# A change to a kernel

A Trainium2 kernel in Tile for eight cores. Each change is traced through the code before it is run; then its result is given, and at the end why.

## The inputs

From the reference program:

~~~python
D_MODEL = 2048
BATCH = 1
SEQ = 1024
DEPTH = 1
HEAD_DIM = 64
N_HEADS_DIL = 12
DIL_PATTERNS = ((128, 1), (512, 4), (2048, 16))
DIL_BLOCK = 128
N_HEADS_GLA = 4
GLA_DK = 128
GLA_DV = 256
GLA_GATE_RANK = 16
GLA_TAU = 16.0
GLA_CHUNK = 64
N_HEADS_MEM = 4
MEM_LEN = 256
REL_BUCKETS = 32
REL_MAX_DIST = 2048
EPS = 1e-6
NEG_INF = -1e30
D_DIL = N_HEADS_DIL * HEAD_DIM
D_GLA_K = N_HEADS_GLA * GLA_DK
D_GLA_V = N_HEADS_GLA * GLA_DV
D_MEM = N_HEADS_MEM * HEAD_DIM
D_MIX = D_DIL + D_GLA_V + D_MEM
IN_SIZES = (D_DIL, D_DIL, D_DIL,
            D_GLA_K, D_GLA_K, D_GLA_V,
            GLA_GATE_RANK,
            D_MEM,
            D_MIX)
D_IN_PROJ = sum(IN_SIZES)
IN_SPLIT_IDX = tuple(int(i) for i in np.cumsum(IN_SIZES)[:-1])
kernel_name = "hybrid_dilated_gla_memory_block"
_drawn_inputs = setup_float32
def setup_float32(seed: int = 0) -> dict:
    key = jax.random.key(0)
    ks = jax.random.split(key, 12)
    nrm = lambda k, shape, s: jax.random.normal(k, shape, jnp.float32) * s
    return {
        "x": nrm(ks[0], (BATCH, SEQ, D_MODEL), 1.0),
        "mem": nrm(ks[1], (BATCH, MEM_LEN, D_MODEL), 1.0),
        "norm_pre_w": 1.0 + nrm(ks[2], (DEPTH, D_MODEL), 0.02),
        "w_in": nrm(ks[3], (DEPTH, D_MODEL, D_IN_PROJ), D_MODEL ** -0.5),
        "rel_bias": nrm(ks[4], (REL_BUCKETS, N_HEADS_DIL), 0.1),
        "w_gla_gate2": nrm(ks[5], (DEPTH, GLA_GATE_RANK, D_GLA_K), GLA_GATE_RANK ** -0.5),
        "b_gla_gate": nrm(ks[6], (DEPTH, D_GLA_K), 0.1),
        "gla_norm_w": 1.0 + nrm(ks[7], (DEPTH, GLA_DV), 0.02),
        "mem_norm_w": 1.0 + nrm(ks[8], (DEPTH, D_MODEL), 0.02),
        "w_mem_kv": nrm(ks[9], (DEPTH, D_MODEL, 2 * D_MEM), D_MODEL ** -0.5),
        "w_out": nrm(ks[10], (DEPTH, D_MIX, D_MODEL), D_MIX ** -0.5),
        "norm_post_w": 1.0 + nrm(ks[11], (DEPTH, D_MODEL), 0.02),
    }
def setup_float32(seed=0):
    import zlib
    import numpy as np
    out = dict(_drawn_inputs(seed))
    spreads = {}
    factors = {'rel_bias': 6.885, 'gla_norm_w': 4.005, 'mem_norm_w': 8.0, 'norm_post_w': 4.111}
    for name, (base, spread) in spreads.items():
        noise = np.random.default_rng([zlib.crc32(name.encode()), seed]).standard_normal(out[name].shape)
        drawn = base * np.exp(spread * noise) if base else spread * noise
        out[name] = __import__('jax').numpy.asarray(drawn.astype(out[name].dtype))
    for name, factor in factors.items():
        out[name] = (out[name] * factor).astype(out[name].dtype)
    return out
def setup_inputs():
    return {k: jnp.asarray(v).astype(jnp.bfloat16) for k, v in setup_float32(0).items()}
~~~

## The kernel

This version passes the check below. Parts that the changes do not touch are left out, as marked.

~~~python
import itertools
import math
import ml_dtypes
import numpy as np
from concourse import bass, mybir
from concourse.libnrt import (
    TRN2_NUM_CORES_PER_NODE,
    PhysicalAddress,
    get_dma_mask_from_physical,
    logical_to_physical_core_id,
)
from concourse.kernels.custom_comms.operand import DstId, remote_transfer
BF16 = mybir.dt.bfloat16
F32 = mybir.dt.float32
AF = mybir.ActivationFunctionType
ALU = mybir.AluOpType
AX = mybir.AxisListType
POOL = mybir.EngineType.Pool
EPS = 1e-6
NEG = -1e30
NH = 3
def input_shard_spec():
    grp = ("core_a", "core_b")
    return {
        "x": (None, "hbm", None),
        "mem": (None, "hbm", None),
        "rel_bias": (None, grp),
        "w_gla_gate2": (None, None, grp),
        "b_gla_gate": (None, grp),
    }
def bucket(dist):
    n = np.maximum(dist, 1).astype(np.float32)
    large = 16 + (
        np.log(n / np.float32(16)) / np.float32(math.log(2048 / 16)) * np.float32(16)
    ).astype(np.int32)
    large = np.minimum(large, 31)
    return np.where(dist < 16, dist, large)
# ... lines 38 to 55 left out
def phys_of(node):
    return [
        logical_to_physical_core_id(lg, node, trn_type="TRN2")
        for lg in range(TRN2_NUM_CORES_PER_NODE)
    ]
def transfer(arm, rank, mask, sem, src, dst):
    lg = arm.logical - arm.logical % 8 + rank
    base = arm.pa.phys - arm.pa.phys % TRN2_NUM_CORES_PER_NODE
# ... lines 64 to 72 left out
        src=src,
        dst=dst,
    )
def legal_mask(arm, rank):
    lg = arm.logical - arm.logical % 8 + rank
    phys = logical_to_physical_core_id(lg % TRN2_NUM_CORES_PER_NODE, arm.node_id_4 & 1, trn_type="TRN2")
    return get_dma_mask_from_physical(arm.pa.phys % TRN2_NUM_CORES_PER_NODE, phys)
def spread(arm, ranks):
    masks, taken = {}, 0
    for k in sorted(ranks, key=lambda k: bin(legal_mask(arm, k)).count("1")):
        free = legal_mask(arm, k) & ~taken
        per = 8 if bin(legal_mask(arm, k)).count("1") == 16 else 4
        mine = [e for e in range(16) if free >> e & 1][:per]
        assert len(mine) == per
        masks[k] = sum(1 << e for e in mine)
        taken |= masks[k]
    return masks
class Plan:
    def __init__(self, banks):
        self.steps, self.banks, self.ahead = {}, banks, 0.0
    def add(self, name, eng, cost, fn, needs=(), bank=None, frees=None, idle=False):
        assert name not in self.steps
        for n in needs:
            assert n in self.steps, (name, n)
        self.steps[name] = dict(name=name, eng=eng, cost=cost, fn=fn, needs=list(needs), bank=bank, frees=frees, idle=idle, ahead=self.ahead)
# ... lines 98 to 137 left out
def kernel(tc, ins, outs):
    nc = tc.nc
    out = outs[0]
    V, S, T, G = nc.vector, nc.scalar, nc.tensor, nc.gpsimd
# ... lines 142 to 165 left out
    ):
        def acc(name, shape=(128, 512), dt=F32):
            return accp.tile(list(shape), dt, name=name, tag="acc")
        turn = itertools.count()
        def tmp(shape, dt, name, bank=None):
            return tmpp.tile(shape, dt, name=name, tag=f"tmp{next(turn) % 5 if bank is None else bank}")
        vpre = sb.tile([16, 128], BF16, name="vpre", tag="th", bufs=2)
# ... lines 173 to 175 left out
        ident = sb.tile([128, 128], BF16, name="ident")
        vecs = sb.tile([35, 128], BF16, name="vecs")
# ... lines 178 to 182 left out
        rb = sb.tile([32, 3], BF16, name="rb")
        gd(out=rb[:], in_=ins["rel_bias"][:, :])
        tab = sb.tile([35, 768], BF16, name="tab", tag="rden0")
        gd(out=tab[:], in_=tab_d[:, :])
        W = w_in[0].rearrange("(k q) c -> q k c", q=128)
        WM = w_mem[0].rearrange("(k q) c -> q k c", q=128)
        Wk = sb.tile([128, 16, 320], BF16, name="Wk", tag="A0")
        Wq = sb.tile([128, 16, 320], BF16, name="Wq", tag="A1")
        Wv = sb.tile([128, 16, 512], BF16, name="Wv", tag="w16")
        Wqk = sb.tile([128, 16, 256], BF16, name="Wqk", tag="Wqk")
        Wg = sb.tile([128, 16, 576], BF16, name="Wg")
        Wm = sb.tile([128, 16, 128], BF16, name="Wm", tag="row", bufs=5)
        xr = [sb.tile([128, 2048], BF16, name=f"xr{t}", tag="row", bufs=5) for t in range(4)]
        def load_v(k0):
            ks = slice(k0, k0 + 8)
            d(out=Wv[:, ks, 0:256], in_=W[:, ks, ds(3328 + 256 * p, 256)])
            d(out=Wv[:, ks, 256:512], in_=W[:, ks, ds(1536 + 192 * p, 256)])
        def load_x(t):
            w = 1024 if t == 0 else 2048
            for c0 in range(0, 2048, w):
                d(out=xr[t][:, c0 : c0 + w], in_=x[0, 128 * t : 128 * t + 128, c0 : c0 + w])
# ... lines 204 to 214 left out
        eps = sb.tile([128, 1], F32, name="eps")
        V.memset(eps[:], EPS)
        onesm = sb.tile([128, 512], BF16, name="onesm")
        G.memset(onesm[:], 1.0)
        reset = sb.tile([128, 512], BF16, name="reset")
        G.memset(reset[:], 1.0)
        G.memset(reset[:, 0:512:64], 0.0)
        vrow = sb.tile([128, 4, 384], BF16, name="vrow")
        vph = sb.tile([128, 4, 384], BF16, name="vph")
        G.memset(vrow[:], 1.0)
        G.memset(vph[:], 1.0)
        mvx = sb.tile([128, 2, 128], BF16, name="mvx")
        G.memset(mvx[:], 1.0)
        nvec = sb.tile([128, 35], F32, name="nvec")
        nwb = sb.tile([128, 16], BF16, name="nwb")
        mwb = sb.tile([128, 16], BF16, name="mwb")
        npre = sb.tile([128, 16], F32, name="npre")
        bg = nvec[:, 34:35]
        def columns():
            vp = tmp([128, 35], BF16, "vp")
            T.transpose(vp[:], vecs[:], ident[0:35, 0:35])
            V.tensor_copy(out=nvec[:], in_=vp[:])
            V.tensor_copy(out=mwb[:], in_=nvec[:, 16:32])
        def pre_columns():
            vp = tmp([128, 16], BF16, "vpp")
            T.transpose(vp[:], vpre[:], ident[0:16, 0:16])
            V.tensor_copy(out=npre[:], in_=vp[:])
            V.tensor_copy(out=nwb[:], in_=vp[:])
        rbx = sb.tile([35, 3, 32], BF16, name="rbx")
        G.memset(rbx[:], 1.0)
        bsrc = sb.tile([96, 2, 384], F32, name="bsrc", tag="st")
        bias1 = sb.tile([128, 3, 256], F32, name="bias1")
        bias23 = sb.tile([128, 3, 256], F32, name="bias23")
        def bias_tiles():
# ... lines 249 to 257 left out
            bd = nc.dram_tensor("bias_scratch", [96, pitch], F32, kind="Internal")
# ... lines 259 to 264 left out
        cst = sb.tile([128, 640], BF16, name="cst")
# ... lines 266 to 268 left out
        rt = sb.tile([128, 2], F32, name="rt")
        d(out=rt[:], in_=rt_d[ds(pid, 1), :, :].rearrange("o q c -> (o q) c"))
        g2w = sb.tile([16, 128], BF16, name="g2w")
        gd(out=g2w[:], in_=ins["w_gla_gate2"][0])
        mr = sb.tile([128, 2048], BF16, name="mr", tag="row", bufs=5)
# ... lines 274 to 278 left out
        def stats_tiles(tag):
            ss = sb.tile([128, 4], F32, name=f"ss_{tag}")
            ja = sb.tile([128, 1024], BF16, name=f"ja_{tag}", tag="PT", bufs=2)
            jv = sb.tile([128, 1024], BF16, name=f"jv_{tag}", tag="PT", bufs=2)
            rstds[tag] = sb.tile([128, 2], F32, name=f"rstd_{tag}")
            return ss, ja, jv, rstds[tag]
        def square_v(jv, row, ss, c, lo, hi):
            V.tensor_tensor_reduce(
                out=jv[:, 0 : hi - lo], in0=row[:, lo:hi], in1=row[:, lo:hi], scale=1.0, scalar=0.0,
                op0=ALU.mult, op1=ALU.add, accum_out=ss[:, c : c + 1],
            )
        def square_s(ja, row, ss, c, lo, hi):
            S.activation(out=ja[:, 0 : hi - lo], in_=row[:, lo:hi], func=AF.Square, accum_out=ss[:, c : c + 1])
        def rsqrt(rstd, ss):
            S.activation(out=rstd[:, 1:2], in_=ss[:, 0:1], func=AF.Ln, scale=1.0 / 2048, bias=rstd[:, 0:1])
            S.activation(out=rstd[:, 1:2], in_=rstd[:, 1:2], func=AF.Exp, scale=-0.5)
        def rest_of(rstd, ss):
            V.tensor_scalar(out=rstd[:, 0:1], in0=ss[:, 1:2], scalar1=1.0 / 2048, scalar2=EPS, op0=ALU.mult, op1=ALU.add)
        def stats(row, tag):
            ss, ja, jv, rstd = stats_tiles(tag)
            square_s(ja, row, ss, 0, 0, 1024)
            square_v(jv, row, ss, 1, 1024, 2048)
            rest_of(rstd, ss)
            rsqrt(rstd, ss)
        def stats_first(row, tag):
            ss, ja, jv, rstd = stats_tiles(tag)
            for h0 in (0, 1024):
                square_s(ja[:, h0 // 2 : h0 // 2 + 512], row, ss, h0 // 512, h0, h0 + 512)
                square_v(jv[:, h0 // 2 : h0 // 2 + 512], row, ss, h0 // 512 + 1, h0 + 512, h0 + 1024)
            V.tensor_reduce(out=ss[:, 0:1], in_=ss[:], axis=AX.X, op=ALU.add)
            S.activation(out=rstd[:, 1:2], in_=ss[:, 0:1], func=AF.Ln, scale=1.0 / 2048, bias=eps[:])
            S.activation(out=rstd[:, 1:2], in_=rstd[:, 1:2], func=AF.Exp, scale=-0.5)
        def scale(row, tag):
            rstd = rstds[tag]
            for c0 in (0, 1024):
                V.tensor_scalar(
                    out=row[:, c0 : c0 + 1024], in0=row[:, c0 : c0 + 1024], scalar1=rstd[:, 1:2], scalar2=None, op0=ALU.mult
                )
        xT = sb.tile([128, 16, 512], BF16, name="xT")
# ... lines 318 to 331 left out
        def xrest(t):
            for i in range(8):
                S.activation(
                    out=xT[:, 8 + i, 128 * t : 128 * t + 128], in_=xps[t][:, i, :], func=AF.Copy, scale=npre[:, 8 + i : 9 + i]
                )
        gv = sb.tile([128, 4, 256], BF16, name="gv")
        kglr = sb.tile([128, 512], BF16, name="kglr")
        k12 = sb.tile([128, 512], BF16, name="k12")
        qz = [sb.tile([128, 512], BF16, name=f"qz{h}") for h in range(4)]
        qb = [sb.tile([128, 512], BF16, name=f"qb{h}") for h in range(3)]
        HP = (slice(64, 128), slice(0, 64), slice(64, 128), slice(0, 64))
        NHP = (slice(0, 64), slice(64, 128), slice(0, 64), slice(64, 128))
# ... lines 344 to 347 left out
        krz = sb.tile([128, 2, 4, 128], BF16, name="krz")
        G.memset(krz[64:128, 0], 0.0)
        G.memset(krz[0:64, 1], 0.0)
        rk12 = sb.tile([128, 512], BF16, name="rk12")
        rk0 = sb.tile([128, 512], BF16, name="rk0")
        rvph = sb.tile([128, 4, 384], BF16, name="rvph")
        rvl = sb.tile([128, 384], BF16, name="rvl")
        rst = sb.tile([128, 256], BF16, name="rst")
        mkvs, rmkv = (sb.tile([128, 128], BF16, name=n) for n in ("mkvs", "rmkv"))
        def mm(o, l, r, k):
            T.matmul(o, l, r, start=(k == 0), stop=(k == 15))
        def full(W_, c0, name):
            ps = acc(name)
            for k in range(16):
                mm(ps[:], W_[:, k, c0 : c0 + 128], xT[:, k, :], k)
            return ps
        jobs, due = [], []
        def job(W_, c0, name, done):
            ps = []
            def step(k):
                if k == 0:
                    ps.append(acc(name))
                mm(ps[0][:], W_[:, k, c0 : c0 + 128], xT[:, k, :], k)
                if k == 15:
                    done(ps[0])
            jobs.extend((step, k) for k in range(16))
        def later(n, fn):
            due.append([n, fn])
        def tick():
            for e in due:
                e[0] -= 1
            for e in [e for e in due if e[0] <= 0]:
                due.remove(e)
                e[1]()
        def fill(n):
            for _ in range(n):
                if jobs:
                    step, k = jobs.pop(0)
                    step(k)
                tick()
        def ph(ap, c):
            return ap[:, c:512:4]
        mg = sb.tile([128, 2, 512], BF16, name="mg")
        md = sb.tile([128, 2, 512], BF16, name="md")
        on = [sb.tile([128, 512], BF16, name=f"on{i}") for i in range(2)]
        vbs = {}
        def vpart(t, k0, k1, c0=0, c1=448):
            if t not in vbs:
                vbs[t] = acc(f"v{t}")
            for k in range(k0, k1):
                T.matmul(
                    vbs[t][:, c0:c1], xT[:, k, 128 * t : 128 * t + 128], Wv[:, k, c0:c1],
                    start=(k == 0 and c0 == 0), stop=(k == 15 and c1 == 448), skip_group_check=True,
                )
        def vout(t):
            vb = vbs[t]
            V.tensor_copy(out=vrow[:, t, 64:192], in_=vb[:, 256:384])
            V.tensor_copy(out=vrow[:, t, 320:384], in_=vb[:, 384:448])
            last = S.copy(out=gv[:, t, :], in_=vb[:, 0:256])
            d(out=vph[32 * t : 32 * t + 32, :, 64:192], in_=vrow[:, t, 64:192])
            d(out=vph[32 * t : 32 * t + 32, :, 320:384], in_=vrow[:, t, 320:384])
            return last
        states = sb.tile([128, 8, 256], BF16, name="states")
# ... lines 411 to 417 left out
        def pair_send(sem, items):
            for arm in tc.SwitchCoreId([POOL], n=128):
                mate = (arm.logical % 8) ^ 1
                cc.remote_dma_fused([transfer(arm, mate, m, cc.sems[sem], a, b) for m, a, b in items])
            cc.wait_inc(cc.sems[sem], 16, acquire=[b for _, _, b in items])
        ENG = {mybir.EngineType.PE, mybir.EngineType.DVE, mybir.EngineType.Activation, mybir.EngineType.Pool}
        order = tc.manual_schedule(engines=ENG)
        order.__enter__()
        warm = sb.tile([128, 512], BF16, name="warm", tag="th", bufs=2)
        V.memset(warm[:], 0.5)
        wp = tmp([128, 512], F32, "wp")
        def warm_up(n):
            for _ in range(n):
                T.matmul(wp[:], warm[:, 0:128], warm[:], start=True, stop=True)
# ... lines 432 to 472 left out
        wo = sb.tile([128, 16, 512], BF16, name="wo", tag="w16")
        memT = sb.tile([128, 16, 128], BF16, name="memT", tag="row", bufs=5)
        def gf(name):
            return sb.tile([128, 512], F32, name=name, tag="gf", bufs=4)
        def keys0(ps):
            S.copy(out=kglr[:], in_=ps[:])
        def keys12(ps):
            nonlocal key_copy
            key_copy = V.tensor_copy(out=k12[:], in_=ps[:])
            pair_send(0, [(0x00FF, k12[:], rk12[:]), (0xFF00, kglr[:], rk0[:])])
        key_copy = None
        kt, qt, qf = (sb.tile([128, 512], BF16, name=n) for n in ("kt", "qt", "qf"))
# ... lines 485 to 491 left out
        def held(after=None, **kw):
            ld = d(**kw)
            tc.add_manual_dep(
                ld.ins, (after or key_copy).ins.name,
                mybir.DependencyInfo(mybir.DependencyClass.Sync, mybir.DependencyReason.DATA),
                reason="keys first",
            )
# ... lines 499 to 503 left out
        def mem_rows(g):
            pt = tmp([128, 8, 128], BF16, f"mtp{g}")
            for i in range(8):
                k = 8 * g + i
                T.transpose(pt[:, i, :], mr[:, 128 * k : 128 * k + 128], ident[:])
            V.tensor_tensor(
                out=memT[:, 8 * g : 8 * g + 8, :], in0=pt[:], in1=mwb[:, 8 * g : 8 * g + 8].unsqueeze(2).to_broadcast([128, 8, 128]), op=ALU.mult
            )
# ... lines 512 to 516 left out
        S.activation(out=az[:], in_=zp[:], func=AF.Abs, bias=bg)
        V.tensor_scalar(out=la[:], in0=zp[:], scalar1=bg, scalar2=0.0, op0=ALU.add, op1=ALU.min)
        fill(3)
        S.activation(out=az[:], in_=az[:], func=AF.Exp, scale=-1.0)
        S.activation(out=az[:], in_=az[:], func=AF.Ln, bias=1.0)
# ... lines 522 to 531 left out
        wpost = sb.tile([128, 512], BF16, name="wpost")
        held(out=wpost[:], in_=ins["norm_post_w"][0:1, ds(512 * p, 512)].to_broadcast([128, 512]))
        V.tensor_tensor_scan(out=cf[:], data0=onesm[:], data1=la[:], initial=0.0, op0=ALU.mult, op1=ALU.add)
        eb, enb, ef = (sb.tile([128, 512], BF16, name=n) for n in ("eb", "enb", "ef"))
        dec = sb.tile([128, 8], F32, name="dec")
        S.activation(out=enb[:], in_=cb[:], func=AF.Exp, scale=-1.0 / 16)
        S.activation(out=eb[:], in_=cb[:], func=AF.Exp, scale=1.0 / 16)
        S.activation(out=dec[:], in_=cb[:, 63:512:64], func=AF.Exp, scale=1.0 / 16)
        S.activation(out=ef[:], in_=cf[:], func=AF.Exp, scale=1.0 / 16)
        bias1m = sb.tile([128, 3, 256], F32, name="bias1m")
# ... lines 542 to 553 left out
        xres = sb.tile([128, 4, 512], BF16, name="xres", tag="row", bufs=5)
# ... lines 555 to 558 left out
        def bank_tile(name, shape, dt, fn):
            def go_(bank):
                t_[name] = tmp(shape, dt, name, bank)
                fn(t_[name])
            return go_
        fills, evacs = [], []
        def project(name, W_, c0, evac, cols=None, shared=False):
            w = cols or slice(0, 512)
            n = w.stop - w.start
            for k in range(0, 16, 512 // n):
                def step(k=k):
                    if k == 0 and not shared:
                        t_[name] = acc(name, (128, n))
                    for i in range(k, k + 512 // n):
                        mm(t_[name][:], W_[:, i, c0 : c0 + 128], xT[:, i, w], i)
# ... lines 574 to 580 left out
        def q_evac(h, bank, prev):
            add(f"qz{h}", "ACT", 0.48, lambda: S.activation(out=qz[h][HP[h], :], in_=t_[bank][HP[h], :], func=AF.Copy, scale=0.125), prev)
            if h < 3:
                add(f"qb{h}", "DVE", 0.35, lambda: V.tensor_copy(
                    out=qb[h][HP[h], :].rearrange("q (b c j) -> q b j c", b=4, c=4),
                    in_=qz[h][HP[h], :].rearrange("q (b j c) -> q b j c", b=4, c=4),
                ), [f"qz{h}"])
        def ev_t2(last):
            q_evac(0, "t2", [last])
            q_evac(3, "t2", [last])
            evacs.append(["qz0", "qz3"])
        def ev_gq(last):
            add("qt", "DVE", 0.6, lambda: V.scalar_tensor_tensor(out=qt[:], in0=t_["gq"][:], scalar=dks, in1=eb[:], op0=ALU.mult, op1=ALU.mult), [last])
            add("qf", "DVE", 0.6, lambda: V.scalar_tensor_tensor(out=qf[:], in0=t_["gq"][:], scalar=dks, in1=ef[:], op0=ALU.mult, op1=ALU.mult), [last])
            evacs.append(["qt", "qf"])
        def ev_t0(last):
            q_evac(1, "t0", [last])
            q_evac(2, "t0", [last])
            evacs.append(["qz1", "qz2"])
        def ev_gk(last):
            add("kt", "DVE", 0.6, lambda: V.tensor_tensor(out=kt[:], in0=t_["gk"][:], in1=enb[:], op=ALU.mult), [last])
            evacs.append(["kt"])
        for q in range(4):
            def mkv_(q=q):
                for k in range(4 * q, 4 * q + 4):
                    mm(t_["mkv"][:], Wm[:, k, :], memT[:, k, :], k)
# ... lines 607 to 613 left out
        def mvp_(t):
            T.transpose(t[:, 0, :], mkvs[64:128, :], ident[64:128, 64:128])
            T.transpose(t[:, 1, :], rmkv[64:128, :], ident[64:128, 64:128])
# ... lines 617 to 620 left out
        def kr_(t):
            for i in range(4):
                T.transpose(t[:, 128 * i : 128 * i + 128], kt[:, 128 * i : 128 * i + 128], ident[:])
# ... lines 624 to 627 left out
        for n in range(8):
            t, hf = divmod(n, 2)
            if hf == 0:
                def up_(u, t=t):
                    for i in range(2):
                        T.matmul(u[:, i, :], krz[:, i, t, :], gv[:, t, :], start=True, stop=True, skip_group_check=True)
                add(f"u{t}", "PE", 0.27, bank_tile(f"u{t}", [128, 2, 256], F32, up_), ["kz0", "kz1"], bank=f"u{t}")
            def tn_(n=n, t=t, hf=hf):
                tn = tns[n] = sb.tile([128, 256], F32, name=f"tn{n}", tag=f"tn{n % 3}")
                u = t_[f"u{t}"][:, hf, :]
                if n == 0:
                    V.tensor_copy(out=tn[:], in_=u)
                else:
                    V.scalar_tensor_tensor(out=tn[:], in0=tns[n - 1][:], scalar=dec[:, n - 1 : n], in1=u, op0=ALU.mult, op1=ALU.add)
            add(f"tn{n}", "DVE", 0.4, tn_, [f"u{t}"] + ([f"tn{n - 1}"] if n else []) + ([f"st{n - 3}"] if n > 2 else []), frees=f"u{t}" if hf else None)
            add(f"st{n}", "ACT", 0.4, lambda n=n: S.activation(out=states[:, n, :], in_=tns[n][:], func=AF.Copy, scale=dec[:, n : n + 1]), [f"tn{n}"])
        def send_states():
            pair_send(2, [(0xFFFF, states[:, 7, :], rst[:])])
            e1.__exit__(None, None, None)
        add("sends", "POOL", 0.3, send_states, ["st7", "sendm"])
        rr = sb.tile([128, 2, 3, 2, 512], BF16, name="rr", tag="st")
        rd, rg = rr[:, 0], rr[:, 1]
        ssr = sb.tile([128, 2, 4, 2], F32, name="ssr")
        e2 = sent = None
        def enter():
            nonlocal e2, cc, sent
            e2 = tc.collective(replica_groups=[list(range(8))], shared_outs=[rr[:], ssr[:, 0, 1:4], x21[:], x31[:]], sems=11, alternate_barrier_sems=True)
            cc = e2.__enter__()
            sent = cc.sems[8]
        def near(arm, rank):
            lm = legal_mask(arm, rank)
            me = arm.logical % 8
            return [e for e in range(16) if lm >> e & 1][(8 * (me // 2 % 2) if bin(lm).count("1") == 16 else 0):][:8]
        def put(sem, pairs, acquire, count, senders=range(8), last=False, wait=True, split=(8,)):
            for arm in tc.SwitchCoreId([POOL], n=512):
                me = arm.logical % 8
                pp_, r = divmod(me, 2)
                if me == 0:
                    if wait:
                        cc.wait_inc(cc.sems[sem], count, acquire=acquire)
                    continue
                if me not in senders:
                    continue
                taken = near(arm, 0)
                masks = [sum(1 << e for e in taken[sum(split[:k]) : sum(split[: k + 1])]) for k in range(len(pairs))]
                cc.remote_dma_fused([
                    transfer(arm, 0, m, cc.sems[sem], src, dst(pp_, r)) for m, (src, dst) in zip(masks, pairs)
                ], local_sem=sent)
                cc.wait_inc(sent, sum(split), acquire_for_writing=[src for src, _ in pairs], block_collective=last)
        fin3 = [sb.tile([128, 4, 512], BF16, name=f"fin3{r}", tag="row", bufs=5) for r in range(2)]
        x21, x31 = (sb.tile([128, 4, 512], BF16, name=f"x{t}1", tag="row", bufs=5) for t in (2, 3))
        sm2, sm3 = (sb.tile([128, 2, 4, 3], F32, name=f"sm{t}") for t in (2, 3))
# ... lines 680 to 682 left out
        for i, z in enumerate((*fin3, sm3, sm2), 2):
            add(f"zero{i}", "POOL", 1.9, lambda z=z: G.memset(z[:], 0.0), ["enter"])
        add("sendx", "POOL", 0.6, lambda: put(
            10, [(xres[:, 2, :], lambda q, r: x21[:, q, :]), (xres[:, 3, :], lambda q, r: x31[:, q, :])],
            [x21[:], x31[:]], 32, senders=(1, 3, 5, 7), split=(4, 4),
        ), ["enter"])
        add("rst", "WIRE", 2.3, lambda: None, ["sends"])
        rstm = sb.tile([128, 256], BF16, name="rstm")
        add("rstm", "DVE", 0.2, lambda: V.tensor_scalar(out=rstm[:], in0=rst[:], scalar1=rt[:, 0:1], scalar2=None, op0=ALU.mult), ["rst"])
        def quad_send(sem, src, dst, acquire):
            for arm in tc.SwitchCoreId([POOL], n=512):
                me = arm.logical % 8
                peers = {j: 2 * ((me // 2) ^ j) + me % 2 for j in (1, 2, 3)}
                masks = spread(arm, peers.values())
                cc.remote_dma_fused([
                    transfer(arm, k, masks[k], cc.sems[sem], src, dst(j)) for j, k in peers.items()
                ], local_sem=sent)
                cc.wait_inc(sent, sum(bin(m).count("1") for m in masks.values()), acquire_for_writing=[src])
            cc.wait_inc(cc.sems[sem], 16, acquire=acquire)
        project("t2", Wq, 0, ev_t2)
        project("gq", Wqk, 128, ev_gq)
        project("t0", Wq, 128, ev_t0)
        def finish(name, bank, olo, mi, val, slot, before=()):
            ov, dv = slice(olo, olo + 64), slice(64 - olo, 128 - olo)
            def ln():
                t_["rd" + name] = sb.tile([128, 512], F32, name=f"rd_{name}", tag="rden" + slot)
                S.activation(out=t_["rd" + name][ov, :], in_=t_[bank][dv, :], func=AF.Ln)
            rd_ = lambda: t_["rd" + name][ov, :]
            add("rl" + name, "ACT", 0.48, ln, [val, *before])
            add("re" + name, "ACT", 0.52, lambda: S.activation(out=rd_(), in_=rd_(), func=AF.Exp, scale=-1.0), ["rl" + name])
            add("on" + name, "DVE", 0.6, lambda: V.tensor_tensor(out=on[mi][ov, :], in0=t_[bank][ov, :], in1=rd_(), op=ALU.mult), ["re" + name], frees=bank)
        def head(h):
            kh, rkh = (kglr, rk0) if h == 0 else (k12, rk12)
            L = M = Mn = J = P = PT = None
            reds = []
            for pi, pair in enumerate(((1, 2), (3, 0), (4, 5), (6, 7))):
# ... lines 719 to 735 left out
                for i, u in enumerate(pair):
                    def red(i=i, u=u, bank=bank):
                        nonlocal L, M
                        if L is None:
                            L = sb.tile([128, 8, 256], F32, name=f"L{h}", tag=f"A{h % 2}")
                            M = sb.tile([128, 8], F32, name=f"M{h}", tag="M", bufs=3)
                        bt = bias23[:, h, :] if u > 3 else (bias1m if u == 0 else bias1)[:, h, :]
                        V.tensor_tensor_reduce(
                            out=L[:, u, :], in0=t_[bank][:, i, :], in1=bt, scale=1.0, scalar=-3e38,
                            op0=ALU.add, op1=ALU.max, accum_out=M[:, u : u + 1],
                        )
                    before = [f"P{h - 2}{k}" for k in range(8)] if h > 1 else []
                    add(f"r{h}{u}", "DVE", 0.345, red, [bank] + before, frees=bank if i else None)
                    reds.append(f"r{h}{u}")
            def maxima():
                nonlocal Mn
                Mn = sb.tile([128, 8], BF16, name=f"Mn{h}", tag="Mn", bufs=3)
                V.tensor_scalar(out=Mn[:], in0=M[:], scalar1=-1.0, scalar2=None, op0=ALU.mult)
            def exchange(mp):
                for b in range(4):
                    T.matmul(mp[:, b, :], selt[:, b, :], Mn[:], start=True, stop=True, skip_group_check=True)
            def joint():
                nonlocal J
                J = sb.tile([128, 8], F32, name=f"J{h}", tag="J", bufs=3)
                mp = t_[f"mp{h}"]
                for c in range(4):
                    cs = slice(32 * c, 32 * c + 32)
                    V.tensor_tensor(out=J[cs, 0:4], in0=Mn[cs, 0:4], in1=mp[cs, :, 4 + c], op=ALU.min)
                    V.tensor_tensor(out=J[cs, 4:8], in0=Mn[cs, 4:8], in1=mp[cs, :, c], op=ALU.min)
# ... lines 765 to 767 left out
            for u in range(8):
                def expo(u=u):
                    nonlocal P
                    if P is None:
                        P = sb.tile([128, 8, 256], BF16, name=f"P{h}", tag=f"P{h % 2}")
                    S.activation(out=P[:, u, :], in_=L[:, u, :], func=AF.Exp, bias=J[:, u : u + 1])
                add(f"P{h}{u}", "ACT", 0.4, expo, [f"J{h}"] + ([f"w{h - 2}{g}" for g in range(2)] if h > 1 else []))
            for g in range(2):
                def turned(pp, g=g):
                    for i in range(4):
                        for s_ in range(2):
                            T.transpose(pp[:, i, s_, :], P[:, 4 * g + i, 128 * s_ : 128 * s_ + 128], ident[:])
                def keep(g=g):
                    nonlocal PT
                    if PT is None:
                        PT = sb.tile([128, 8, 2, 128], BF16, name=f"PT{h}", tag=f"PTh{h % 2}")
                    V.tensor_copy(out=PT[:, 4 * g : 4 * g + 4], in_=t_[f"w{h}{g}"][:])
                add(f"w{h}{g}", "PE", 0.53, bank_tile(f"w{h}{g}", [128, 4, 2, 128], BF16, turned), [f"P{h}{4 * g + i}" for i in range(4)], bank=f"w{h}{g}")
                add(f"pt{h}{g}", "DVE", 0.6, keep, [f"w{h}{g}"] + ([f"val{h - 2}"] if h > 1 else []), frees=f"w{h}{g}")
            def values(ob):
                hv = slice(128 * h, 128 * h + 128)
                for u in (1, 2, 3, 0, 4, 5, 6, 7):
# ... lines 790 to 796 left out
                    for s_ in range(2):
                        T.matmul(
                            od, vs[s_], PT[:, u, s_, :],
                            start=(u == 1 and s_ == 0), stop=(u == 7 and s_ == 1),
                            skip_group_check=True,
                        )
# ... lines 803 to 807 left out
        Pm = sb.tile([128, 4, 256], BF16, name="Pm", tag="PT", bufs=2)
        PTm = sb.tile([128, 4, 2, 128], BF16, name="PTm", tag="PT", bufs=2)
        for g in range(2):
            def mlog(lp, g=g):
                for i in range(2):
                    t = 2 * g + i
                    for c, keys in enumerate((mkvs, rmkv)):
                        T.matmul(
                            lp[:, i, 128 * c : 128 * c + 128], qz[3][:, 128 * t : 128 * t + 128], keys[:],
                            start=True, stop=True, skip_group_check=True,
                        )
            def mmax(g=g):
                t_[f"nm{g}"] = sb.tile([128, 2], F32, name=f"nm{g}", tag="nm", bufs=4)
                V.tensor_reduce(out=t_[f"nm{g}"][:], in_=t_[f"lm{g}"][:], axis=AX.X, op=ALU.max, negate=True)
# ... lines 822 to 827 left out
        def mturn(pp):
            for t in range(4):
                for s_ in range(2):
                    T.transpose(pp[:, t, s_, :], Pm[:, t, 128 * s_ : 128 * s_ + 128], ident[:])
        def mval(ob):
            for s_ in range(2):
                T.matmul(ob[:].rearrange("q (a b) -> q a b", b=128), mvx[:, s_, :], PTm[:, :, s_, :], start=(s_ == 0), stop=(s_ == 1))
# ... lines 835 to 838 left out
        def scores(ap_):
            for t in range(4):
                sl = slice(128 * t, 128 * t + 128)
                T.matmul(ap_[:, sl], kt[:, sl], qt[:, sl], start=True, stop=True, skip_group_check=True)
        at = sb.tile([128, 512], BF16, name="at")
# ... lines 844 to 848 left out
        def square_tile(i):
            sq[i] = sb.tile([128, 512], BF16, name=f"sq{i}", tag="th", bufs=2)
            return sq[i][:]
        gn = [sb.tile([128, 512], BF16, name=f"gn{i}", tag=("eb", "enb")[i]) for i in range(2)]
        for i in range(2):
            def outs_(g_, i=i):
                dv = slice(128 * i, 128 * i + 128)
                for t in range(4):
                    sl = slice(128 * t, 128 * t + 128)
                    T.matmul(g_[:, sl], gv[:, t, dv], at[:, sl], start=(t == 0), stop=False, skip_group_check=True)
                for n in range(1, 8):
                    sl = slice(64 * n, 64 * n + 64)
                    T.matmul(g_[:, sl], states[:, n - 1, dv], qt[:, sl], start=False, stop=False, skip_group_check=True)
                T.matmul(g_[:], rstm[:, dv], qf[:], start=False, stop=True, skip_group_check=True)
            add(f"go{i}", "PE", 0.77, bank_tile(f"go{i}", [128, 512], F32, outs_), ["at", "rstm", "qf", "st6"], bank=f"go{i}")
        def rounded():
            t_["gob"] = sb.tile([128, 512], BF16, name="gob", tag="PT", bufs=2)
            V.tensor_copy(out=t_["gob"][:], in_=t_["go0"][:])
        add("gob", "DVE", 0.6, rounded, ["go0", "ppm"])
        add("sq0", "DVE", 0.33, lambda: V.tensor_tensor(out=square_tile(0), in0=t_["gob"][:], in1=t_["gob"][:], op=ALU.mult), ["gob"])
        add("sq1", "ACT", 0.48, lambda: S.activation(out=square_tile(1), in_=t_["go1"][:], func=AF.Square), ["go1"])
        def sums(ssp):
            T.matmul(ssp[:], onesm[:, 0:128], sq[0][:], start=True, stop=True)
        add("sqs", "DVE", 0.33, lambda: V.tensor_tensor(out=sq[0][:], in0=sq[0][:], in1=sq[1][:], op=ALU.add), ["sq0", "sq1"])
        add("ssp", "PE", 0.27, bank_tile("ssp", [128, 512], F32, sums), ["sqs"], bank="ssp")
        grs = gf("grs")
        add("gr0", "ACT", 0.57, lambda: S.activation(out=grs[:], in_=t_["ssp"][:], func=AF.Ln, scale=1.0 / 256, bias=eps[:]), ["ssp"], frees="ssp")
# ... lines 876 to 884 left out
        def gate_tile(i, kind):
            if "gx" not in t_:
                t_["gx"] = sb.tile([128, 2, 4, 512], BF16, name="gx", tag="Wqk")
            return t_["gx"][:, kind, i, :]
        th_ = [gf("th23"), gf("th01")]
        N_ = 0.06 + 256 / 950
        A_ = 0.06 + 256 / 1100
        def gate(i, hf, cols, other, ready, dst, land, sem):
            name = f"gp{i}{hf}"
            src = dst[:, cols]
            g = lambda: gate_tile(i, 0)[:, cols]
            b = lambda: gate_tile(i, 1)[:, cols]
            e = th_[i < 2][:, 256 * (i % 2) : 256 * (i % 2) + cols.stop - cols.start]
            def ev(last):
                if hf == 0:
                    add(f"g{name}", "DVE", N_, lambda: V.tensor_scalar(out=g(), in0=t_[name][:], scalar1=-60.0, scalar2=None, op0=ALU.max), [last])
                    add(f"e{name}", "ACT", A_, lambda: S.activation(out=e, in_=g(), func=AF.Exp, scale=-1.0), [f"g{name}"])
                    add(f"l{name}", "ACT", A_, lambda: S.activation(out=e, in_=e, func=AF.Ln, bias=1.0), [f"e{name}"])
                    add(f"b{name}", "ACT", A_, lambda: S.activation(out=b(), in_=e, func=AF.Exp, scale=-1.0), [f"l{name}"])
                    add(f"o{name}", "DVE", 0.2, lambda: V.tensor_tensor(out=g(), in0=g(), in1=other[:, cols], op=ALU.mult), [f"e{name}"] + ready)
                    add(f"m{name}", "DVE", 0.2, lambda: V.tensor_tensor(out=src, in0=b(), in1=g(), op=ALU.mult), [f"b{name}", f"o{name}"])
                    evacs.append([f"g{name}"])
                else:
                    add(f"b{name}", "ACT", A_, lambda: S.activation(out=b(), in_=t_[name][:], func=AF.Tanh, scale=0.5), [last, "tanh"])
                    add(f"g{name}", "DVE", N_, lambda: V.scalar_tensor_tensor(out=g(), in0=t_[name][:], scalar=0.5, in1=other[:, cols], op0=ALU.mult, op1=ALU.mult), [last, f"b{name}"] + ready, frees=name if i > 1 else None)
                    add(f"m{name}", "DVE", N_, lambda: V.scalar_tensor_tensor(out=src, in0=b(), scalar=1.0, in1=g(), op0=ALU.add, op1=ALU.mult), [f"b{name}", f"g{name}"])
                    if i < 2:
                        evacs.append([f"g{name}", f"b{name}"])
                add(f"send{name}", "POOL", 0.3, lambda: quad_send(sem, src, lambda j: land[:, j - 1, cols], [land[:, :, cols]]), [f"m{name}", "enter"])
                add(f"wire{name}", "WIRE", 4.0 if hf == 0 else 2.0, lambda: None, [f"send{name}"])
            return ev
        for hf in range(2):
            rows = slice(256 * hf, 256 * hf + 256)
            if hf == 1:
                add("tanh", "ACT", 1.3, lambda: S.preload_act_table_set("exp_and_others"), [f"bgp{i}0" for i in range(4)] + ["rem", "reh0", "reh1", "reh2"])
            for i, c0 in ((2, 320), (3, 448), (1, 0), (0, 128)):
                if hf == 1 and i < 2:
                    rows = slice(256, 384)
                other, ready, dst, land = {
# ... lines 924 to 927 left out
                }[i]
                project(f"gp{i}{hf}", Wg, c0, gate(i, hf, rows, other, ready, dst, land, 4 * hf + i), rows, shared=hf == 1 and i > 1)
        plan.run({"DVE": 1.5, "ACT": 2.0})
        S.preload_act_table_set("natural_log_exp_and_others")
        fin2 = [sb.tile([128, 4, 512], BF16, name=f"fin2{r}", tag=f"P{r}") for r in range(2)]
        for z in fin2:
            V.memset(z[:], 0.0)
        x20 = sb.tile([128, 4, 512], BF16, name="x20", tag="PTh0")
        yr = sb.tile([128, 4], F32, name="yr")
        yw = {}
        def yk(y, t, j, i, first=False, last=False, cols=slice(0, 512)):
            src = (md if i < 2 else mg)[:, i % 2, :] if j == 0 else (rd if i < 2 else rg)[:, j - 1, i % 2, :]
            T.matmul(y[:], src[:, 128 * t : 128 * t + 128], wo[:, 4 * j + i, cols], start=first, stop=last)
        snd2, snd3 = (sb.tile([128, 512], BF16, name=f"snd{t}", tag=("eb", "enb")[t - 2]) for t in (2, 3))
        def norm_steps(t):
            tr = sb.tile([128, 1], F32, name=f"tr{t}", tag="nm", bufs=4)
            V.tensor_reduce(out=tr[:], in_=ssr[:, t].rearrange("q a b -> q (a b)"), axis=AX.X, op=ALU.add)
            S.activation(out=yr[:, t : t + 1], in_=tr[:], func=AF.Ln, scale=1.0 / 2048, bias=eps[:])
            yield
            S.activation(out=yr[:, t : t + 1], in_=yr[:, t : t + 1], func=AF.Exp, scale=-0.5)
            V.scalar_tensor_tensor(
                out=xres[:, t, :], in0=yw[t][:], scalar=yr[:, t : t + 1], in1=xres[:, t, :], op0=ALU.mult, op1=ALU.add
            )
            yield
        def send_rows(t, sem, rows=slice(0, 128)):
            put(
                sem, [(xres[rows, t, :], lambda q, r: fin[r][t][rows, 512 * q : 512 * q + 512])],
                [fin[0][t][rows, 512:2048], fin[1][t][rows]], 56,
            )
        def square_rows(c, src, w, to):
            jk = sb.tile([128, 512], BF16, name=f"jk{c}", tag="th", bufs=2)
            return S.activation(out=jk[:, 0:w], in_=src, func=AF.Square, accum_out=to)
        def send_rows_by_relay(t, sem, sem2):
            for arm in tc.SwitchCoreId([POOL], n=512):
                me = arm.logical % 8
                pp_, r = divmod(me, 2)
                dst = fin[r][t][:, 512 * pp_ : 512 * pp_ + 512]
                if me == 0:
                    cc.wait_inc(cc.sems[sem], 40, acquire=[
                        fin[0][t][:, 1024:1536], fin[1][t][:, 0:512], fin[1][t][:, 1024:1536],
                        fin[0][t][0:64, 512:1024], fin[1][t][0:64, 512:1024],
                    ])
                    continue
                rows_ = slice(0, 64 if pp_ == 1 else 128)
                to, s_ = (me - 2, sem2) if pp_ == 3 else (0, sem)
                cc.remote_dma_fused([
                    transfer(arm, to, sum(1 << e for e in near(arm, to)), cc.sems[s_], xres[rows_, t, :], dst[rows_])
                ], local_sem=sent)
                cc.wait_inc(sent, 8, acquire_for_writing=[xres[rows_, t, :]])
        def send_late(t, sem):
            rows_, cols = slice(64, 128), slice(512, 1024)
            for arm in tc.SwitchCoreId([POOL], n=512):
                me = arm.logical % 8
                pp_, r = divmod(me, 2)
                if me == 0:
                    cc.wait_inc(cc.sems[sem], 16, acquire=[fin[0][t][rows_, cols], fin[1][t][rows_, cols]])
                elif pp_ == 1:
                    cc.remote_dma_fused([
                        transfer(arm, 0, sum(1 << e for e in near(arm, 0)), cc.sems[sem], xres[rows_, t, :], fin[r][t][rows_, cols])
                    ], local_sem=cc.sems[10])
                    cc.wait_inc(cc.sems[10], 8, acquire_for_writing=[xres[rows_, t, :]])
        def relay(t, sem):
            for arm in tc.SwitchCoreId([POOL], n=512):
                me = arm.logical % 8
                pp_, r = divmod(me, 2)
                if me == 0:
                    cc.wait_inc(cc.sems[sem], 16, acquire=[fin[0][t][:, 1536:2048], fin[1][t][:, 1536:2048]])
                elif pp_ == 2:
                    rows_ = fin[r][t][:, 1536:2048]
                    cc.wait_inc(cc.sems[sem], 8, acquire=[rows_])
                    cc.remote_dma_fused([
                        transfer(arm, 0, sum(1 << e for e in near(arm, 0)), cc.sems[sem], rows_, rows_)
                    ], local_sem=cc.sems[10])
                    cc.wait_inc(cc.sems[10], 8, acquire_for_writing=[rows_])
        def piece(t, cols, name):
            y = acc(name, (128, cols.stop - cols.start))
            n = [(j, i) for i in (2, 3, 1, 0) for j in range(4)]
            for q, (j, i) in enumerate(n):
                yk(y, t, j, i, first=q == 0, last=q == 15, cols=cols)
            return y
        def rows(t):
            yw[t] = gf(f"yw{t}")
            for k, cols in enumerate((slice(0, 384), slice(384, 512))):
                y = piece(t, cols, f"y{t}{k}")
                square_rows(10 * t + k, y[:], cols.stop - cols.start, ssr[:, t, 0, k : k + 1])
                V.tensor_tensor(out=yw[t][:, cols], in0=y[:], in1=wpost[:, cols], op=ALU.mult)
            quad_send(t or 9, ssr[:, t, 0], lambda j: ssr[:, t, j], [ssr[:, t, 1:4]])
        def raw_rows(t, k, cols, last=False):
            y = piece(t, cols, f"y{t}{k}")
            snd, sm, fin_ = raw[t][:3]
            def data():
                V.tensor_tensor(out=snd[:, cols], in0=y[:], in1=wpost[:, cols], op=ALU.mult)
                put(4 + t, [(snd[:, cols], lambda q, r: fin_[r][:, q, cols])], [], 0, wait=False, last=last and t == 3)
            def sums():
                square_rows(10 * t + k, y[:], cols.stop - cols.start, sm[:, 0, 0, k : k + 1])
                if last:
                    put(
                        6 if t == 2 else 12, [(sm[:, 0, 0], lambda q, r: sm[:, r, q])], [sm[:, 0, 1:4], sm[:, 1]], 7,
                        wait=t == 3, split=(1,),
                    )
            for step in (sums, data) if last and t == 3 else (data, sums):
                step()
        def await_rows(t, pieces):
            sm, fin_ = raw[t][1:3]
            put(
                4 + t, [], [fin_[0][:, 1:4], fin_[1][:]] + ([sm[:, 0, 1:4], sm[:, 1]] if t == 2 else []),
                56 * pieces + (7 if t == 2 else 0), senders=(),
            )
        turned = [(0, 0), (0, 1), (0, 2), (0, 3)]
        rs, dg, blocks = {}, {}, {}
        def stats(t):
            sm = raw[t][1]
            q3 = rs[t] = sb.tile([128, 2], F32, name=f"q{t}")
            V.tensor_reduce(out=q3[:], in_=sm[:].rearrange("q r a b -> q r (a b)"), axis=AX.X, op=ALU.add)
            S.activation(out=q3[:], in_=q3[:], func=AF.Ln, scale=1.0 / 2048, bias=eps[:])
            S.activation(out=q3[:], in_=q3[:], func=AF.Exp, scale=-0.5)
        def diagonal(t):
            dg[t] = sb.tile([128, 128], BF16, name=f"dg{t}")
            S.activation(out=dg[t][:], in_=ident[:], func=AF.Copy, scale=rs[t][:, 0:1])
        def x_part(t, ns=range(4)):
            for n in ns:
                r, q = turned[n]
                blocks[t, n] = acc(f"blk{t}{n}") if t == 3 and n else tmp([128, 512], F32, f"blk{t}{n}", n if t == 2 else 4)
                T.matmul(blocks[t, n][:], ident[:], raw[t][3 + r][:, q, :], start=True, stop=False, skip_group_check=True)
        def y_part(t, ns=range(4)):
            snd, _, fin_ = raw[t][:3]
            for n in ns:
                r, q = turned[n]
                T.matmul(blocks[t, n][:], dg[t][:], fin_[r][:, q, :] if r or q else snd[:], start=False, stop=True, skip_group_check=True)
        def dve_blocks(t, qs):
            fin_, x1_ = raw[t][2], raw[t][4]
            for q in qs:
                V.scalar_tensor_tensor(
                    out=x1_[:, q, :], in0=fin_[1][:, q, :], scalar=rs[t][:, 1:2], in1=x1_[:, q, :], op0=ALU.mult, op1=ALU.add
                )
        def pool_blocks(t, rq):
            for r, q in rq:
                y_, x_ = raw[t][2][r][:, q, :], raw[t][3 + r][:, q, :]
                G.tensor_tensor(out=y_, in0=y_, in1=rs[t][:, r : r + 1].to_broadcast([128, 512]), op=ALU.mult)
                G.tensor_tensor(out=x_, in0=x_, in1=y_, op=ALU.add)
        def act_blocks(t, ns):
            for n in ns:
                r, q = turned[n]
                S.copy(out=raw[t][3 + r][:, q, :], in_=blocks[t, n][:])
        def late_projs():
            lp = {}
            for i, c0 in ((1, 0), (0, 128)):
                lp[i] = tmp([128, 128], F32, f"gp{i}2", i)
                for k in range(16):
                    mm(lp[i][:], Wg[:, k, c0 : c0 + 128], xT[:, k, late], k)
            return lp
        late = slice(384, 512)
        x30 = sb.tile([128, 4, 512], BF16, name="x30", tag="Wqk")
        raw = {2: (snd2, sm2, fin2, x20, x21), 3: (snd3, sm3, fin3, x30, x31)}
        def late_gates(lp):
            gx2 = sb.tile([128, 2, 2, 128], BF16, name="gx2", tag="PT", bufs=2)
            g, b = ([gx2[:, kind, i, :] for i in range(2)] for kind in range(2))
            e = [th_[1][:, 256 * i : 256 * i + 128] for i in range(2)]
            def low(i):
                V.tensor_scalar(out=g[i], in0=lp[i][:], scalar1=-60.0, scalar2=None, op0=ALU.max)
            def exp(i):
                S.activation(out=e[i], in_=g[i], func=AF.Exp, scale=-1.0)
            def ln(i):
                S.activation(out=e[i], in_=e[i], func=AF.Ln, bias=1.0)
            def times(i):
                V.tensor_tensor(out=g[i], in0=g[i], in1=on[i][:, late], op=ALU.mult)
            def send(i):
                V.tensor_tensor(out=md[:, i, late], in0=b[i], in1=g[i], op=ALU.mult)
                quad_send(3 if i else 9, md[:, i, late], lambda j: rd[:, j - 1, i, late], [rd[:, :, i, late]])
# ... lines 1097 to 1106 left out
            times(0)
            ln(0)
            next(norm)
            send_rows_by_relay(1, 5, 2)
            S.activation(out=b[0], in_=e[0], func=AF.Exp, scale=-1.0)
            send(0)
        for t in range(2):
            rows(t)
            if t == 0:
                e2.__exit__(None, None, None)
                f0, f1 = (sb.tile([128, 2, 2048], BF16, name=f"fin{t}", tag=f"A{t}") for t in range(2))
                fin = [[f0[:, r], f1[:, r]] for r in range(2)]
                e3 = tc.collective(
                    replica_groups=[list(range(8))],
                    shared_outs=[rd[:, :, :, late], ssr[:, 1, 1:4], f0[:], f1[:], fin2[0][:], fin2[1][:], fin3[0][:], fin3[1][:], sm2[:, 0, 1:4], sm2[:, 1], sm3[:, 0, 1:4], sm3[:, 1]],
                    sems=13,
                    alternate_barrier_sems=True,
                )
                cc = e3.__enter__()
                sent = cc.sems[8]
                d(out=x20[:].rearrange("q a b -> q (a b)"), in_=x[0, 256:384, :])
                d(out=x30[:].rearrange("q a b -> q (a b)"), in_=x[0, 384:512, :])
            if t == 0:
                for _ in norm_steps(0):
                    pass
        send_rows(0, 4)
        late_gates(late_projs())
        raw_rows(2, 0, slice(0, 256))
        raw_rows(2, 1, slice(256, 512), last=True)
        relay(1, 2)
        send_late(1, 11)
        await_rows(2, 2)
        stats(2)
        diagonal(2)
# ... lines 1141 to 1143 left out
        dve_blocks(2, (1,))
        raw_rows(3, 2, slice(384, 512), last=True)
        for n in range(4):
            x_part(2, (n,))
# ... lines 1148 to 1151 left out
        pool_blocks(2, ((1, 3),))
        await_rows(3, 3)
        stats(3)
        diagonal(3)
# ... lines 1156 to 1181 left out
~~~

## The check

Each version is built for the chip and then run in the instruction-level simulator with its race detector on. The run must end, and the outputs must be finite and agree with the reference within bounds. A version can fail by a data race, a semaphore race, a deadlock, NaN or inf, wrong values, a read of memory that it has not written, or a refusal by the build. The simulator fills memory that was never written with NaN and refuses most reads of bytes that still belong to an earlier tile. Tile gives a tile its slot at its first write; tiles of one tag take their slots in the order in which the code first writes them, while other ready work may be reordered; a deadlock over slots is found when the kernel is built. The race detector takes semaphore waits and drains, with what follows from them, as order. Queue order serves between TensorE's matmuls and transposes, except in the row-tile case below; on another engine it does not order a compute instruction's write after an earlier compute instruction's read, whatever the distance. It also counts as data races, when nothing orders them, two engines on one PSUM bank and 32-partition quadrant, reads included; two matmuls from different row tiles of one tiling mode into one bank and quadrant; and two Pool instructions in which different Q7 cores both read or both write the same 16 partitions, the cores being counted from each operand's start partition. A wait on an engine's compute instruction covers its earlier compute instructions. Most reads of SBUF or PSUM bytes last written under another tensor's name are refused, padding included.

## Change 1, to the kernel above

~~~diff
--- before.py
+++ after.py
@@ -954,9 +954,10 @@
                 sem, [(xres[rows, t, :], lambda q, r: fin[r][t][rows, 512 * q : 512 * q + 512])],
                 [fin[0][t][rows, 512:2048], fin[1][t][rows]], 56,
             )
-        def square_rows(c, src, w, to):
-            jk = sb.tile([128, 512], BF16, name=f"jk{c}", tag="th", bufs=2)
-            return S.activation(out=jk[:, 0:w], in_=src, func=AF.Square, accum_out=to)
+        def square_rows(c, src, w, to, junk=None):
+            if junk is None:
+                junk = sb.tile([128, 512], BF16, name=f"jk{c}", tag="th", bufs=2)[:, 0:w]
+            return S.activation(out=junk, in_=src, func=AF.Square, accum_out=to)
         def send_rows_by_relay(t, sem, sem2):
             for arm in tc.SwitchCoreId([POOL], n=512):
                 me = arm.logical % 8
@@ -1019,14 +1020,14 @@
                 V.tensor_tensor(out=snd[:, cols], in0=y[:], in1=wpost[:, cols], op=ALU.mult)
                 put(4 + t, [(snd[:, cols], lambda q, r: fin_[r][:, q, cols])], [], 0, wait=False, last=last and t == 3)
             def sums():
-                square_rows(10 * t + k, y[:], cols.stop - cols.start, sm[:, 0, 0, k : k + 1])
+                square_rows(10 * t + k, y[:], cols.stop - cols.start, sm[:, 0, 0, k : k + 1], snd[:, cols] if last else None)
                 if last:
-                    put(
-                        6 if t == 2 else 12, [(sm[:, 0, 0], lambda q, r: sm[:, r, q])], [sm[:, 0, 1:4], sm[:, 1]], 7,
-                        wait=t == 3, split=(1,),
-                    )
-            for step in (sums, data) if last and t == 3 else (data, sums):
+                    put(t + 10 if t == 2 else 13, [(sm[:, 0, 0], lambda q, r: sm[:, r, q])], [sm[:, 0, 1:4], sm[:, 1]], 7, split=(1,))
+            for step in (sums, data) if last else (data, sums):
                 step()
+        def await_rows(t, pieces):
+            fin_ = raw[t][2]
+            put(4 + t, [], [fin_[0][:, 1:4], fin_[1][:]], 56 * pieces, senders=())
         def await_rows(t, pieces):
             sm, fin_ = raw[t][1:3]
             put(
@@ -1119,7 +1120,7 @@
                 e3 = tc.collective(
                     replica_groups=[list(range(8))],
                     shared_outs=[rd[:, :, :, late], ssr[:, 1, 1:4], f0[:], f1[:], fin2[0][:], fin2[1][:], fin3[0][:], fin3[1][:], sm2[:, 0, 1:4], sm2[:, 1], sm3[:, 0, 1:4], sm3[:, 1]],
-                    sems=13,
+                    sems=14,
                     alternate_barrier_sems=True,
                 )
                 cc = e3.__enter__()
~~~

### Trace

1. Hunks in order.
 - `square_rows` gains `junk=None`. With None it still makes `jk{c}` (tag "th"); otherwise the ACT Square writes its elementwise result to the given AP.
 - `raw_rows.sums`: for the last piece the junk is `snd[:, cols]`. The sums `put` moves to `t + 10 if t == 2 else 13`, so 12 for t=2 (was 6) and 13 for t=3 (was 12). `wait` now defaults to True for both.
 - Step order becomes `(sums, data) if last`, so t=2's last piece also squares first.
 - A new `def await_rows` is inserted: `put(4 + t, ..., 56 * pieces, senders=())`, with no sm.
 - The third collective's `sems` goes from 13 to 14.

2. Junk operand. For t=2 the last piece is `slice(256, 512)`. The tile `y` is `acc(name, (128, 256))`, so src is [128,256] fp32 in PSUM and out is `snd2[:, 256:512]`, [128,256] BF16 in SBUF. For t=3 it is `slice(384, 512)`, with y [128,128] and `snd3[:, 384:512]`. Shapes agree. ACT may read PSUM and write bf16 SBUF, since the 4-byte write rule concerns PSUM outputs only. `accum_out` is fp32 in sm, as before.

3. Slot of snd. `snd2` has tag "eb", shared with `gn[0]` and `eb`. Its first writer is piece 0's `data` on DVE (`out=snd[:, cols]`, columns 0:256), because piece 0 is not last and runs data first. By the last piece the slot is held, so ACT's write is an ordinary one. For t=3 the last piece carries k=2; the calls for k=0 and 1 lie in left-out lines, and `await_rows(3, 3)` expects three pieces. Even if the last piece came first, ACT's write would simply take the slot.

4. Does ACT's junk survive into the message? After `sums`, `data` runs `V.tensor_tensor(out=snd[:, cols], in0=y[:], in1=wpost[:, cols])` over exactly the same columns. That is a write after write across engines on one tile, which Tile tracks and for which it emits a semaphore. The remote DMA then reads snd after DVE. The earlier piece's DMA reads columns 0:256, disjoint from 256:512. On PSUM, ACT and DVE both read `y`; Tile's bank tracking serialises the pair in either order. This question closes with right values in snd.

5. The "th" ring. Two `jk` tiles fewer are allocated, one for each last piece. The remaining tiles of tag "th" keep their order in two slots, and nobody reads `jk`.

6. Semaphore indices. `sems=14` gives indices 0 to 13. Printed uses in the third collective: 1 (`quad_send(t or 9` in `rows(1)`), 2 (relay), 3 and 9 (late gates), 4 (`send_rows(0, 4)`), 5, 6, 7, 8 (`sent`), 10, 11, 12, 13. Index 13 is in range. Index 12 now belongs to t=2 alone and 13 to t=3 alone.

7. The sums `put` at t=2. On core 0, `if wait: cc.wait_inc(cc.sems[12], 7, acquire=[sm[:, 0, 1:4], sm[:, 1]])`. On cores 1 to 7, `split=(1,)` takes one engine, `taken[0:1]`, and the message raises sem 12 on core 0 by 1. The total is 7 × 1 = 7, and the wait asks for 7. Each sender waits `sent` for 1. Core 0 waits before it goes on to its remaining Pool work, but do the senders need anything from core 0 at that point? Their sums depend on their own `y` and on earlier exchanges that core 0 has already issued in its Pool order. This wait is met.

8. The data `put` at t=2. `put(4 + t, ..., [], 0, wait=False, ...)` uses sem 6. Senders 1 to 7 raise it by 8 each with `split=(8,)`. Piece 0 adds 7 × 8 = 56 and piece 1 adds 56, for 112 on core 0.

9. Which `await_rows` runs? The hunk adds a new definition, then shows as unchanged context a second `def await_rows(t, pieces):` beginning `sm, fin_ = raw[t][1:3]`. That is the old body, still present directly after the new one. Python rebinds the name at the second `def`, so the added version is dead and calls reach the old one.

10. Its count for `await_rows(2, 2)`: `56 * pieces + (7 if t == 2 else 0)` = 112 + 7 = 119, on sem `4 + t` = 6. Formerly the 7 came from the sums `put` on `6 if t == 2 else 12`; 112 + 7 = 119 balanced. Now the 7 go to sem 12, and core 0 has already waited for them there.

11. Could anything else raise sem 6 in this collective? The other printed calls are `quad_send(t or 9` in `rows(1)` → 1, `send_rows(0, 4)` → 4, `send_rows_by_relay(1, 5, 2)` → 5 and 2, `relay(1, 2)` → 2 and local 10, `send_late(1, 11)` → 11 and local 10, late `quad_send(3 if i else 9` → 3 and 9, the sums puts → 12 and 13, and t=3 data → 7, with `sent` (8) as the local semaphore of the rest. The gate sends that used `4 * hf + i` = 6 belong to the second collective, closed by `e2.__exit__`, and each was announced by its own wait for 16. No printed line adds to 6 beyond 112. The left-out parts of `late_gates` and the tail cannot be read; the passing count of 119 was filled exactly by the two data pieces and the sums, so no further increment was part of that balance.

12. Consequence on core 0: `put(6, [], ..., 119, senders=())` executes `cc.wait_inc(cc.sems[6], 119, ...)` on the Pool queue. The semaphore stops at 112. The Pool engine never passes it, and `stats(2)`, which reads sm2 and follows the acquire, the later blocks and the output stores of their rows on core 0 never run. Cores 1 to 7 skip, being outside `senders=()`.

13. The t=3 path for completeness: sums on 13 total 7 and wait for 7. Data on 7 total 3 × 56 = 168, and `await_rows(3, 3)` waits for 168. That side balances, but core 0 stands behind the wait of step 12.

14. A race met earlier? The double acquire of sm2 comes first at sem 12 and again at sem 6; the first already orders the incoming writes. Sems 12 and 13 each have one producer group and one wait, with no mixed increments. No earlier fault appears in the printed lines.

15. Weighing: the stale second `await_rows` still expects the 7 sums increments on sem 6, where only 112 of 119 can arrive. This holds on every schedule. A builder refusal over the repeated acquire is a remote alternative. The forecast is a hang on core 0 at the wait for t=2's rows.

Verdict before the run: it deadlocks (chance of passing: 3 in 100).

### Result

The version deadlocked.

~~~text
concourse.bass_interp.DeadlockException: Deadlock detected!
 Core 0 deadlocked waiting for Sem117 (DVE_88), sem=178 is_ge 179 in instruction I-20463
 Core 0 deadlocked waiting for Sem111 (collective_10_88), sem=128 is_ge 135 in instruction I-58412
~~~

## Trying a fix

Steps 9 and 10 found it. In core 0's second line, `sem=128 is_ge 135` is short by exactly 7: the second `await_rows` still adds `(7 if t == 2 else 0)`, while the sums now raise slot 12. Deleting that stale definition leaves the intended 56 * 2.

~~~diff
--- before.py
+++ after.py
@@ -1029,10 +1029,4 @@
             fin_ = raw[t][2]
             put(4 + t, [], [fin_[0][:, 1:4], fin_[1][:]], 56 * pieces, senders=())
-        def await_rows(t, pieces):
-            sm, fin_ = raw[t][1:3]
-            put(
-                4 + t, [], [fin_[0][:, 1:4], fin_[1][:]] + ([sm[:, 0, 1:4], sm[:, 1]] if t == 2 else []),
-                56 * pieces + (7 if t == 2 else 0), senders=(),
-            )
         turned = [(0, 0), (0, 1), (0, 2), (0, 3)]
         rs, dg, blocks = {}, {}, {}
~~~

With one definition left, slot 6 announces 112 and receives 2 × 56, and slot 7 stays at 168. The sm2 reads wait on slot 12 for 7, announced with its own acquire by the sums put. The remaining risk is a left-out use of slot 12 or 13, or a race on `sent` now that the sums of t=2 leave before the data. The t=3 path already used that order, so this weighs little. Chance of passing: 86 in 100.

The patched version passed the check.

The pass confirms that the stale definition was the fault and that 112 fits slot 6; the patched version was not run on a chip. The patch cures the fault and adds no order: the acquire of `sm2` stays in the sums put, and nothing of the change is given up. The forecast's "slot 7 stays at 168" rests in part on left-out lines, which hold two of the three pieces. No other printed place needs mending.

## Why change 1 failed

The rule is settled from the tools' source: by default `cc.wait_inc` only declares a count, and this core's later accesses of the acquired buffers wait until all of it arrives, so the announced total has to equal what the senders add. Before the change the sums of t=2 raised sem 6 and supplied the extra term of the same body. A chip would hang too, since nothing sends the missing increments (not run).

The trace in hindsight. Steps 9 and 10 decided it.

Step 7, "Core 0 waits before it goes on to its remaining Pool work", is false: that `wait_inc` executes nothing, and later accesses of `sm` wait. Its "Each sender waits `sent` for 1" and step 10's "core 0 has already waited for them there" make the same mistake: a count is declared, and no engine is held. Step 12, "executes `cc.wait_inc(cc.sems[6], 119, ...)` on the Pool queue" and "The Pool engine never passes it", is false for the same reason: the accesses to the acquired buffers stall. Step 13, "core 0 stands behind the wait of step 12", falls with it; its 168 rests in part on left-out lines.

Step 12's "stops at 112" is the count within this use; the message shows 128 against 135, with the same gap. The results settle step 11's doubt: left-out lines did not supply the 7, and the patched version passes at 112.

To carry over. When a change moves increments to another semaphore and rewrites the helper that announces the count, check that no older definition of the helper follows it, then recount the announced total against the senders that remain.
